# A change to a kernel

A Trainium2 kernel in raw Bass. Each change is traced through the code before it is run; then its result is given, and at the end why.

## The inputs

From the reference program:

~~~python
D_MODEL = 1024
BATCH = 1
SEQ = 1024
DEPTH = 1
DEC_BATCH = 8
DEC_SEQ = 8
PAST_LEN = 8192
PAGE_SIZE = 128
N_MEM = 256
MEM_HEADS = 4
MEM_DH = D_MODEL // MEM_HEADS
RET_HEADS = 4
RET_W = D_MODEL // 2
RET_DV = RET_W // RET_HEADS
RET_DK = RET_DV // 2
RET_QK = RET_HEADS * RET_DK
RET_CHUNK = 128
ROPE_BASE = 10000.0
RWKV_N = 64
RWKV_W = D_MODEL - RET_W
RWKV_HEADS = RWKV_W // RWKV_N
LORA_W = 64
LORA_A = 64
LORA_G = 128
LNX_EPS = 64e-5
N_RET_COLS = 2 * RET_QK + 2 * RET_W
N_RWKV_COLS = 3 * RWKV_W + LORA_W + LORA_A + LORA_G
N_IN_COLS = N_RET_COLS + N_RWKV_COLS
N_GROUPS = 4
EXP_PER_GROUP = 8
N_EXPERTS = N_GROUPS * EXP_PER_GROUP
TOP_K = 2
D_EXPERT = D_MODEL // 2
MOE_BLOCK = 128
EPS = 1e-6
kernel_name = 'hymba_retnet_rwkv7_hmoe_step'
~~~

The reference program's inputs, by name, type and shape:

~~~text
x_prompt: float32 [1, 1024, 1024]
x_sample: float32 [8, 8, 1024]
mem_prompt: float32 [1, 256, 1024]
state_ret: float32 [1, 8, 4, 64, 128]
state_rwkv: float32 [1, 8, 8, 64, 64]
state_shift: float32 [1, 8, 1792]
cache_mem_k: float32 [1, 8, 256, 4, 256]
cache_mem_v: float32 [1, 8, 256, 4, 256]
g_mix: float32 [1, 1024]
w_in: float32 [1, 1024, 3328]
ret_gn: float32 [1, 512]
rwkv_mu: float32 [1, 1792]
rwkv_w0: float32 [1, 512]
rwkv_w2: float32 [1, 64, 512]
rwkv_a0: float32 [1, 512]
rwkv_a2: float32 [1, 64, 512]
rwkv_g2: float32 [1, 128, 512]
rwkv_k_k: float32 [1, 512]
rwkv_k_a: float32 [1, 512]
rwkv_r_k: float32 [1, 8, 64]
rwkv_lnx_w: float32 [1, 512]
rwkv_lnx_b: float32 [1, 512]
w_out: float32 [1, 1024, 1024]
g_mem_q: float32 [1, 1024]
g_mem_kv: float32 [1, 1024]
w_mq: float32 [1, 1024, 1024]
w_mk: float32 [1, 1024, 1024]
w_mv: float32 [1, 1024, 1024]
w_mo: float32 [1, 1024, 1024]
g_ffn: float32 [1, 1024]
w_group_router: float32 [1, 1024, 4]
b_group_router: float32 [1, 4]
w_expert_router: float32 [1, 1024, 32]
b_expert_router: float32 [1, 32]
w_e_gate: float32 [1, 32, 1024, 512]
w_e_up: float32 [1, 32, 1024, 512]
w_e_down: float32 [1, 32, 512, 1024]
g_final: float32 [1024]
~~~

## The kernel

This version passes the check below. Parts that the changes do not touch are left out, as marked.

~~~python
from contextlib import ExitStack
import numpy as np
import concourse.bass as bass
from concourse import mybir
ALU = mybir.AluOpType
ACT = mybir.ActivationFunctionType
AX = mybir.AxisListType
F32 = mybir.dt.float32
I32 = mybir.dt.int32
U32 = mybir.dt.uint32
P = 128
D = 1024
KC = D // P
SEQ = 1024
DB, DS = 8, 8
NS = DB * DS
NT = SEQ // P
TILES = NT + 1
ROWS = TILES * P
PAST = 8192
NMEM, MH, MDH = 256, 4, 256
# ... lines 22 to 29 left out
NG, EPG = 4, 8
NE = NG * EPG
# ... lines 32 to 118 left out
def wide_row(ap, n):
    return ap.rearrange("(a n) -> a n", a=1).broadcast_to([P, n])
# ... lines 121 to 126 left out
        self.ident, self.i64 = sb("ident", [P, P]), sb("i64", [P, WN])
        self.lev = sb("lev", [P, LEVELS + 1, CH])
        self.mset = sb("mset", [P, 2, 4, P])
        self.after = sb("after", [P, P])
# ... lines 131 to 133 left out
        rows = {"rwkv_r_k": d["rwkv_r_k"][0].rearrange("h n -> (h n)")}
# ... lines 135 to 139 left out
def phase_project(core, PS, odd_hi, odd_lo, w, mx):
    nc, d, sem = core.nc, core.dram, core.sem
    S_ = lambda n: sem("pj_" + n)
# ... lines 143 to 146 left out
    W, HALF, BUFS, MB = 512, KC // 2, 5, 3
# ... lines 148 to 161 left out
    with ExitStack() as ctx:
# ... lines 163 to 174 left out
        with nc.Block() as block:
            @block.sync
            def _(sp):
# ... lines 178 to 186 left out
                def load_x(t):
                    if t >= 2:
                        sp.wait_ge(S_("squares"), t - 1)
                    sp.dma_start(x[:, t % 2], d["x"][t * P:(t + 1) * P, :]).then_inc(S_(f"x_loaded{t % 2}"), 16)
# ... lines 191 to 222 left out
                def load_constants():
                    sp.wait_ge(S_("w_split"), KC * NCH)
                    sp.wait_ge(S_("projected"), TILES * (NCH - 1))
                    with nc.allow_non_contiguous_dma(reason="small rows, once"):
                        for dst, src in mx.constants(d):
                            sp.dma_start(dst, src).then_inc(S_("mixer_consts"), 16)
# ... lines 229 to 283 left out
            def _(v):
                lk = Steps(v, S_("dve_own"))
                def w_low(c, k):
                    n = CHUNKS[c][1]
                    v.wait_ge(S_("w_high"), KC * c + k + 1)
                    src = piece(c, k // HALF)[:, k % HALF * n:(k % HALF + 1) * n]
                    v.scalar_tensor_tensor(w_lo[c % 2][:, k, 0:n], src, g[:, k:k + 1], as_f32(w_hi[c % 2][:, k, 0:n]), ALU.mult, ALU.subtract).then_inc(S_("w_split"), 1)
# ... lines 291 to 295 left out
                def shares(c, t, src, cols):
# ... lines 297 to 308 left out
                    v.scalar_tensor_tensor(out[0:r, n % BUFS, 0:width], src, rstd, pm[0:r, b, 0:width], ALU.mult, ALU.subtract).then_inc(S_("dve_evicted"), 1)
                def evict(c, t):
# ... lines 311 to 314 left out
                    src = PS[:, n % 8, 0:width]
# ... lines 316 to 325 left out
                v.wait_ge(S_("g_loaded"), 16)
# ... lines 327 to 356 left out
            def _(po):
                po.memset(expo[:], -0.5).then_inc(S_("expo"), 1)
                po.wait_ge(S_("expo"), 1)
                for t in range(TILES):
                    po.wait_ge(S_("squares"), t + 1)
                    po.tensor_scalar(st[:, t, 1:2], st[:, t, 0:1], 1.0 / D, EPS, ALU.mult, ALU.add).then_inc(S_("ms"), 1)
# ... lines 363 to 374 left out
            def _(act):
                def w_high(c, k):
# ... lines 377 to 380 left out
                    src = piece(c, k // HALF)[:, k % HALF * n:(k % HALF + 1) * n]
                    act.activation(w_hi[c % 2][:, k, 0:n], src, ACT.Copy, scale=g[:, k:k + 1]).then_inc(S_("w_high"), 1)
# ... lines 383 to 399 left out
                act.dma_start(g[:], d["g_mix"]).then_inc(S_("g_loaded"), 16)
                act.dma_start(ss[:], d["state_shift"]).then_inc(S_("mu_loaded"), 16)
                act.dma_start(mus[:], d["mu_rows"]).then_inc(S_("mu_loaded"), 16)
                act.dma_start(mu[:], wide_row(d["rwkv_mu"][0], NRW)).then_inc(S_("mu_loaded"), 16)
                act.wait_ge(S_("g_loaded"), 16)
# ... lines 405 to 456 left out
def phase_mixers(core, PS, mx):
# ... lines 458 to 465 left out
    with ExitStack() as ctx:
        sb = lambda n, s, t=F32: ctx.enter_context(nc.sbuf_tensor("mx_" + n, s, t))
        pin, rope, vec, wa, g2, ident, i64 = mx.pin, mx.rope, mx.vec, mx.wa, mx.g2, mx.ident, mx.i64
        lev, mset, after, chunk, dbias, cdec, seq, kdec = mx.lev, mx.mset, mx.after, mx.chunk, mx.dbias, mx.cdec, mx.seq, mx.kdec
# ... lines 470 to 491 left out
        S, St = sb("S", [P, RP, RDV]), sb("St", [P, RP, RDV])
# ... lines 493 to 502 left out
        rows = [slice(0, CH), slice(CH, P)]
# ... lines 504 to 514 left out
        S_ = lambda n: sem("mx_" + n)
        before = lambda i, l, g: 2 * (LEVELS - 1) * i + 2 * (l - 1) + g
# ... lines 517 to 519 left out
        with nc.Block() as block:
            @block.sync
            def _(sp):
# ... lines 523 to 544 left out
                def store_ret(i):
                    sp.wait_ge(S_("o_r_ready"), i + 1)
                    sp.dma_start(d["mixed"][i * P:(i + 1) * P, 0:RW], o_r[:]).then_inc(S_("o_r_stored"), 16)
                def store_rwkv(i):
                    sp.wait_ge(S_("o_w_ready"), i + 1)
                    sp.dma_start(d["mixed"][i * P:(i + 1) * P, RW:D], o_w[:]).then_inc(S_("o_w_stored"), 16)
# ... lines 551 to 1011 left out
            def _(pe):
# ... lines 1013 to 1078 left out
                def turn(i):
                    pe.wait_ge(S_("operands"), i + 1)
                    if i >= 1:
                        pe.wait_ge(S_("U_ready"), 2 * i)
                    for n, t in enumerate((A_, B_, R_, K_)):
                        if n == 2 and i >= 1:
                            pe.wait_ge(S_("y_copied"), i)
                        for m in range(HP):
                            ins = pe.transpose(PS[:, n, m * P:(m + 1) * P], stage[:, i % 2, t, m * P:(m + 1) * P], ident[:])
                        ins.then_inc(S_("turned"), 1)
# ... lines 1089 to 1098 left out
                def retention_sample_out():
                    r = slice(0, NS)
                    pe.wait_ge(S_("oT_ready"), 1)
                    for m in range(RP):
                        for q in range(PR):
                            h = 2 * m + q
                            mm(PS[r, 5, hv[h]], oT[:, (q * RP + m) * NS:(q * RP + m + 1) * NS], ident[:], stop=False)
# ... lines 1106 to 1234 left out
                def pair(i):
                    j = i + 1
                    turn(i)
# ... lines 1238 to 1273 left out
                for m in range(HP):
                    for b in range(DB):
                        ins = pe.transpose(PS[:, m, b * WN:(b + 1) * WN], Sv[:, b, 2 * m:2 * m + 2, :].rearrange("p h k -> p (h k)"), ident[0:WN, 0:WN])
# ... lines 1277 to 1283 left out
                turn(NT)
# ... lines 1285 to 1298 left out
                for m in range(HP):
                    mm(PS[r, 5, m * P:(m + 1) * P], AU(m, 0), ident[:], start=m == 0, stop=False)
                for m in range(HP):
                    mm(PS[r, 4, m * P:(m + 1) * P], AU(m, 1), ident[:], start=m == 0, stop=False)
# ... lines 1303 to 1337 left out
                for m in range(HP):
                    ins = pe.transpose(PS[0:WN, 4, m * P:(m + 1) * P], U[:, 2 * NT % 3, m, :], ident[:])
                ins.then_inc(S_("U_turns"), 1)
def phase_attention(core, PS, routed, raw, gate_hi, first_rows, ident):
    nc, d, sem = core.nc, core.dram, core.sem
    S_ = lambda n: sem("at_" + n)
    F32R = mybir.dt.float32r
    NR = NG + NE
    SC = MDH ** -0.5
    MT = NMEM // P
    RING, PIECE = 3, 2
    NPC = KC // PIECE
    WK, WV, W_OUT, WQ, WO = range(5)
    NAMES = ("w_mk", "w_mv", "w_out", "w_mq", "w_mo")
    HB, CLEARS = 3, 5
    with ExitStack() as ctx:
        sb = lambda n, s, t=F32: ctx.enter_context(nc.sbuf_tensor("at_" + n, s, t))
        x_hi, x_lo = sb("x_hi", [P, KC, D], F32R), sb("x_lo", [P, KC, D], F32R)
        with ExitStack() as first:
            y_hi, y_lo = [first.enter_context(nc.sbuf_tensor("at_" + n, [P, KC, D], F32R)) for n in ("y_hi", "y_lo")]
        slots = sb("slots", [P, DB, MT, D])
        Vm = sb("v", [P, MT, D])
# ... lines 1360 to 1368 left out
        O, tmp = sb("O", [P, 2, TILES, NG, EPG]), sb("tmp", [P, 2, TILES, NE])
        M, before = sb("M", [P, TILES, NE]), sb("before", [P, TILES + 1, NE])
        s = sb("s", [P, 12, TILES])
        og, tg, sel = sb("og", [P, TILES, NG]), sb("tg", [P, TILES, NG]), sb("sel", [P, TILES, EPG, NG])
        el, te, o1, o2 = [sb(n, [P, TILES, EPG]) for n in ("el", "te", "o1", "o2")]
        fold, gc = sb("fold", [P, NS]), sb("gc", [P, KC])
        sb("rest", [P, 3 * 2 * KC * P - 32 - (NS + KC + 2 * P + NCNT + 2 * TILES + PAIRS * (CAP + NE) + 4 * TILES * NE + (2 * TILES + 1) * NE + 12 * TILES + 2 * TILES * NG
                                         + TILES * EPG * NG + 4 * TILES * EPG)])
        h = sb("h", [P, HB, D])
        sb("ident_home", [P, P])
        rows = sb("rows", [P, D])
        gf, wr = sb("gf", [P, D]), sb("wr", [P, KC, NR])
        br, L, st = sb("br", [P, NR]), sb("L", [P, TILES, NR]), sb("st", [P, 32])
        gkv, g, expo = sb("gkv", [P, KC]), sb("g", [P, KC]), sb("expo", [P, 2])
        with ExitStack() as first:
            ring = first.enter_context(nc.sbuf_tensor("at_ring", [P, RING, PIECE, D], F32))
        qT, p = sb("qT", [P, KC, P]), sb("p", [P, MH, NMEM])
        bT, hn = sb("bT", [P, KC, P]), sb("hn", [P, D])
# ... lines 1387 to 1392 stand in the diff
        two = lambda b: PS[:, b:b + 2, :].rearrange("p a (c t) -> p (a c) t", t=P)
        flat2 = lambda b: PS[:, b:b + 2, :].rearrange("p a n -> p (a n)")
        piece = lambda a, j: NPC * a + j
# ... lines 1396 to 1408 left out
        with nc.Block(no_gpsimd_drain=True) as block:
            @block.sync
            def _(sp):
                def load_piece(a, j):
                    n = piece(a, j)
                    if n >= RING:
                        sp.wait_ge(S_("split"), n - RING + 1)
# ... lines 1416 to 1424 stand in the diff
                    sp.dma_start(h[:, t % HB], d["x"][t * P:(t + 1) * P, :]).then_inc(S_(f"h_loaded{t % HB}"), 16)
                def store_h1(t):
                    sp.wait_ge(S_("h1_ready"), t + 1)
# ... lines 1428 to 1433 left out
                    n = TILES + i
                    sp.wait_ge(S_("h2_ready"), i + 1)
                    sp.dma_start(d["h2"][i * P:(i + 1) * P, :], h[:, n % HB]).then_inc(S_(f"h_stored{n % HB}"), 16)
# ... lines 1437 to 1473 stand in the diff
                    store_h1(t)
                    if t == 0:
                        sp.wait_ge(S_("v_ready"), MT)
                        sp.dma_start(d["out_mv"].rearrange("(p m) n -> p m n", m=MT), Vm[:]).then_inc(S_("mv_stored"), 16)
                    if t + 3 < TILES:
                        load_mixed(t + 3)
                        load_x(t + 3)
                    if 1 <= t <= 3:
                        load_piece(WO, t - 1)
                    if t + 3 >= TILES:
                        load_h1(t + 3 - TILES)
                def load_values(gq):
                    sp.wait_ge(S_("keys_used"), gq + 1)
                    for b in range(4 * gq, 4 * gq + 4):
                        sp.dma_start(slots[:, b], d["cache_mem_v"][0, b].rearrange("(p m) h n -> p m (h n)", m=MT)).then_inc(S_(f"values{b}"), 16)
                for i in range(NT):
                    if i == NT - 1:
# ... lines 1491 to 1496 left out
                    if i < CLEARS:
                        lo, hi = NE + NOVER * i // CLEARS, NE + NOVER * (i + 1) // CLEARS
                        sp.dma_start(d["blocks"][lo * P:hi * P, :], d["zero_row"][0:1, 0:D].broadcast_to([(hi - lo) * P, D])).then_inc(S_("blocks_cleared"), 16)
                    if i == NT - 2:
# ... lines 1501 to 1503 left out
                        for dst, src in ((strict[:], d["upper"]), (cnt_c[:], d["count"]), (valid[:], d["valid"]), (token[:], d["token"]), (fold[:], d["i64"])):
                            sp.dma_start(dst, src).then_inc(S_("tables"), 16)
                sp.wait_ge(S_("routed"), NT)
                sp.dma_start(wr[:], d["w_router"]).then_inc(S_("router_s"), 16)
# ... lines 1508 to 1519 left out
            def _(po):
# ... lines 1521 to 1527 left out
                def sample_queries():
# ... lines 1529 to 1532 left out
                    for hd in range(MH):
                        dst = qz[:, 2 * hd:2 * hd + 2, :].rearrange("p c (b x) -> p c b x", x=MH * DS)[:, :, :, hd * DS:(hd + 1) * DS]
                        po.tensor_copy(dst, qT[:, 2 * hd:2 * hd + 2, 0:NS].rearrange("p c (b t) -> p c b t", t=DS)).then_inc(S_("qz"), 1)
# ... lines 1536 to 1549 left out
                for b in range(2):
                    po.indirect_dma_start(xg[:, b], None, d["hn"], bass.IndirectOffsetOnAxis(ap=slot_tok[:, b:b + 1], axis=0)).then_inc(landed[b], 16)
            @block.vector
            def _(v):
                lk = Steps(v, S_("dve"))
                def low(a, j):
                    n = piece(a, j)
                    lo, hi = home[a % 2][1], home[a % 2][0]
                    v.wait_ge(S_("high"), n + 1)
                    ks = slice(PIECE * j, PIECE * (j + 1))
                    if a != WQ:
                        v.tensor_tensor(lo[:, ks, :], ring[:, n % RING], as_f32(hi[:, ks, :]), ALU.subtract).then_inc(S_("split"), 1)
                        return
                    for k in range(PIECE):
                        c = PIECE * j + k
                        ins = v.scalar_tensor_tensor(lo[:, c, :], ring[:, n % RING, k], g[:, c:c + 1], as_f32(hi[:, c, :]), ALU.mult, ALU.subtract)
                    ins.then_inc(S_("split"), 1)
                def mean_square(src, scratch, sums, out):
# ... lines 1568 to 1573 stand in the diff
                    v.wait_ge(S_("mem_high"), m + 1)
                    v.tensor_tensor(a_lo[:, m], Vm[:, m].rearrange("p (c t) -> p c t", t=P), as_f32(a_hi[:, m]), ALU.subtract).then_inc(S_("memT"), 1)
                def keys_turned(m):
                    v.wait_ge(S_("k_turned"), m + 1)
# ... lines 1578 to 1593 left out
                def front(i):
# ... lines 1595 to 1598 left out
                    else:
                        v.wait_ge(S_("mix_turned"), TILES)
# ... lines 1601 to 1612 left out
                def maxima(i, n, bank):
# ... lines 1614 to 1617 left out
                    src = PS[:, bank:bank + 2, :].rearrange("p a (b m) -> p (a b) m", m=NMEM)[:, 0:n, :]
                    lk(v.tensor_reduce(st[:, 12:12 + n], src, AX.X, ALU.max))
# ... lines 1620 to 1634 left out
                def logits(i):
                    v.wait_ge(S_("routed"), i + 1)
                    v.tensor_tensor(L[:, i], PS[:, lg_bank(i), 0:NR], br[:], ALU.add).then_inc(S_("lg_ready"), 1)
                def back_sum(i):
# ... lines 1639 to 1644 left out
                    mean_square(h[:, n % HB], hn[:], st[:, 29:30], ms_c(1)).then_inc(S_("back_ms"), 1)
                def sample_sum():
# ... lines 1647 to 1654 left out
                    v.tensor_tensor(rows[:], h[:, SB], gf[:], ALU.mult).then_inc(S_("h2_gained"), 1)
                def sample_logits():
                    v.wait_ge(S_("routed"), TILES)
                    v.wait_ge(S_("back_rstd"), TILES)
                    v.scalar_tensor_tensor(L[0:NS, NT], PS[0:NS, lg_bank(NT), 0:NR], rstd_c(1)[0:NS], br[0:NS], ALU.mult, ALU.add).then_inc(S_("lg_ready"), 1)
                def back_row(i):
# ... lines 1661 to 1663 left out
                    v.scalar_tensor_tensor(hn[:].rearrange("p (c q) -> p q c", c=KC), by_row(h[:, n % HB]), rstd_c(1), by_row(gf[:]),
# ... lines 1665 to 1668 left out
                def pick(dst, src, best, t, n):
                    lk(red(best, src, AX.X, ALU.max))
                    lk(tt(t, src, bc(best.unsqueeze(2), NT, n), ALU.is_equal))
                    lk(tt(t, t, bc(desc[:, 0:n].unsqueeze(1), NT, n), ALU.mult))
                    lk(red(s[:, 11, 0:NT], t, AX.X, ALU.max))
                    lk(tt(dst, t, bc(s[:, 11, 0:NT].unsqueeze(2), NT, n), ALU.is_equal))
                def prompt_choices():
# ... lines 1676 to 1679 left out
                    gl = L[:, pr, 0:NG]
                    pick(og[:, pr], gl, s[:, 0, pr], tg[:, pr], NG)
                    tt(tg[:, pr], gl, bc(s[:, 0, pr].unsqueeze(2), NT, NG), ALU.subtract).then_inc(S_("g_shift"), 1)
                    lk(tt(sel[:, pr], L[:, pr, NG:NR].rearrange("p t (g e) -> p t e g", g=NG), bc(og[:, pr].unsqueeze(2), NT, EPG, NG), ALU.mult))
# ... lines 1684 to 1688 left out
                    for k, o in enumerate((o1, o2)):
                        ins = tt(O[:, k, pr], bc(og[:, pr].unsqueeze(3), NT, NG, EPG), bc(o[:, pr].unsqueeze(2), NT, NG, EPG), ALU.mult)
# ... lines 1691 to 1722 left out
                def pick_one(dst, src, best, t, n, scale=None):
                    top = s[:, 11, NT:TILES]
                    lk(red(best, src, AX.X, ALU.max))
                    lk(v.scalar_tensor_tensor(t, src, best, desc[:, 0:n], ALU.is_equal, ALU.mult))
                    lk(red(top, t, AX.X, ALU.max))
                    if scale is None:
                        return v.tensor_scalar(dst, t, top, None, ALU.is_equal)
                    return v.tensor_scalar(dst, t, top, scale, ALU.is_equal, ALU.mult)
                def sample_places():
                    at = lambda j: s[:, j, NT:TILES]
                    gl = L[:, NT, 0:NG]
                    v.wait_ge(S_("lg_ready"), TILES)
                    lk(pick_one(og[:, NT], gl, at(0), tg[:, NT], NG, valid[:, NT:TILES]))
                    v.tensor_scalar(tg[:, NT], gl, at(0), None, ALU.subtract).then_inc(S_("g_shift"), 1)
                    lk(tt(sel[:, NT], L[:, NT, NG:NR].rearrange("p (g e) -> p e g", g=NG), bc(og[:, NT].unsqueeze(1), EPG, NG), ALU.mult))
# ... lines 1738 to 1741 left out
                    for k, o in enumerate((o1, o2)):
                        ins = tt(O[:, k, NT], bc(og[:, NT].unsqueeze(2), NG, EPG), bc(o[:, NT].unsqueeze(1), NG, EPG), ALU.mult)
# ... lines 1744 to 1758 left out
                    lk(ins)
                    red(expert[:, :, NT:TILES], tmp[:, :, NT:TILES], AX.X, ALU.add)
                    v.wait_ge(S_("table"), 1)
# ... lines 1762 to 1783 stand in the diff
                keys_turned(1)
                low(WQ, 2)
                v.wait_ge(S_("wv_used"), NPC)
                v.wait_ge(S_("mem_rstd"), 1)
                v.tensor_scalar(Vm[:, 0], flat2(0), st[:, 8:9], None, ALU.mult).then_inc(S_("v_ready"), 1)
                mix_low(0)
                low(WQ, 3)
                mix_low(1)
                v.wait_ge(S_("consts"), 16 * 5)
                for t in range(TILES):
                    add_mix(t)
                    if t + 2 < TILES:
                        mix_low(t + 2)
                    if t == NT - 1:
                        h_low(0)
                        for j in range(3):
                            low(WO, j)
                h_low(1)
                low(WO, 3)
                front(0)
                front(1)
                for i in range(NT):
                    maxima(i, MH, 4)
                    if i >= 1:
                        back_row(i - 1)
# ... lines 1809 to 1830 left out
                for gq in range(2):
                    v.wait_ge(S_("os_high"), 4 * gq + 4)
                    for hd in range(MH):
                        dst = slice(gq * NS // 2, (gq + 1) * NS // 2)
                        low = slice(NS + gq * NS // 2, NS + (gq + 1) * NS // 2)
                        v.tensor_tensor(o_hi[:, 2 * hd:2 * hd + 2, low].rearrange("p c (b t) -> p c b t", t=DS), own_head(hd, (6, 2)[gq]),
                                        as_f32(o_hi[:, 2 * hd:2 * hd + 2, dst]).rearrange("p c (b t) -> p c b t", t=DS), ALU.subtract).then_inc(S_("os_low"), 1)
                prompt_places()
                v.wait_ge(S_("router_s"), 16 * 2)
                tt(wr[:], wr[:], bc(gc[:].unsqueeze(2), KC, NR), ALU.mult).then_inc(S_("wr_gained"), 1)
# ... lines 1841 to 1845 left out
            def _(act):
                def high(a, j):
                    n = piece(a, j)
                    hi = home[a % 2][0]
                    act.wait_ge(S_(f"raw{n % RING}"), 16 * (n // RING + 1))
                    if a == WO and j == NPC - 1:
                        act.wait_ge(S_("mix_out"), TILES)
                    elif a >= W_OUT:
                        act.wait_ge(S_(("wk_used", "wv_used", "w_out_used")[a - W_OUT]), j + 1)
                    if a != WQ:
                        act.copy(hi[:, PIECE * j:PIECE * (j + 1), :], ring[:, n % RING]).then_inc(S_("high"), 1)
                        return
                    for k in range(PIECE):
                        c = PIECE * j + k
                        ins = act.activation(hi[:, c, :], ring[:, n % RING, k], ACT.Copy, scale=g[:, c:c + 1])
                    ins.then_inc(S_("high"), 1)
# ... lines 1862 to 1864 left out
                def mix_high(t):
                    act.wait_ge(S_("mix_turned"), t + 1)
                    if t >= 2:
                        act.wait_ge(S_("mix_out"), t - 1)
                    else:
                        act.wait_ge(S_("wv_used"), NPC)
# ... lines 1871 to 1881 left out
                def query_rows(i):
# ... lines 1883 to 1886 left out
                    else:
                        act.wait_ge(S_("mix_turned"), TILES)
# ... lines 1889 to 1893 left out
                def query_turned(i):
# ... lines 1895 to 1897 left out
                    else:
                        act.wait_ge(S_("split"), NPC * 5)
# ... lines 1900 to 1914 left out
                    act.copy(bT[:], two(6)).then_inc(S_("pT"), 1)
                def o_high(i):
                    act.wait_ge(S_("valued"), i + 1)
# ... lines 1918 to 1938 stand in the diff
                act.wait_ge(S_("wv_used"), NPC)
                act.activation(Vm[:, 1], flat2(2), ACT.Copy, scale=st[:, 9:10]).then_inc(S_("v_ready"), 1)
                high(WQ, 3)
# ... lines 1942 to 1944 left out
                for j in range(3):
                    high(WO, j)
                h_high(1)
                high(WO, 3)
# ... lines 1949 to 1959 left out
                for gq in range(2):
# ... lines 1961 to 1966 left out
                    for hd in range(MH):
                        dst = slice(gq * NS // 2, (gq + 1) * NS // 2)
                        act.copy(o_hi[:, 2 * hd:2 * hd + 2, dst].rearrange("p c (b t) -> p c b t", t=DS), own_head(hd, (6, 2)[gq])).then_inc(S_("os_high"), 1)
# ... lines 1970 to 1980 left out
                act.activation(hn[:], h[:, SB], ACT.Square, scale=D ** -0.5, accum_out=st[:, 29:30]).then_inc(S_("s_square"), 1)
# ... lines 1982 to 1986 left out
                act.activation(hn[:].rearrange("p (c q) -> p q c", c=KC), by_row(rows[:]), ACT.Copy, scale=rstd_c(1)).then_inc(S_("hn_ready"), 1)
# ... lines 1988 to 1994 left out
            def turn(pe, src, bank):
                for c in range(KC):
                    ins = pe.transpose(PS[:, bank + c // 4, c % 4 * P:c % 4 * P + P], src[:, c * P:(c + 1) * P], ident[:])
                return ins
# ... lines 1999 to 2008 left out
                return ins
            @block.tensor
            def _(pe):
# ... lines 2012 to 2029 stand in the diff
                        pe.wait_ge(S_("h1_ready"), t - 1)
                    else:
                        pe.wait_ge(S_("v_ready"), MT)
                    for j in range(NPC):
                        if t == 0:
                            pe.wait_ge(S_("split"), piece(W_OUT, j) + 1)
                        ins = project(pe, W_OUT, j, 2 * (t % 2), a_hi[:, t % 2], a_lo[:, t % 2] if t < NT else None)
                        if t == TILES - 1 and j < NPC - 1:
                            ins.then_inc(S_("w_out_used"), 1)
                    return ins
                def turn_h(i):
# ... lines 2041 to 2046 left out
                    turn(pe, h[:, n % HB], h_bank(i)).then_inc(S_("h_turned"), 1)
                def queries(i):
                    par = (TILES + i) % 2
                    pe.wait_ge(S_("hT"), i + 1)
                    if i == 0:
                        pe.wait_ge(S_("h1_ready"), NT)
                        pe.wait_ge(S_("split"), NPC * WO)
                    elif i >= 2:
                        pe.wait_ge(S_("h2_ready"), i - 1)
                    for j in range(NPC):
                        ins = project(pe, WQ, j, 2, a_hi[:, par], a_lo[:, par] if i < NT else None)
                    ins.then_inc(S_("queried"), 1)
                def turn_q(i):
# ... lines 2060 to 2062 left out
                    turn(pe, rows, 4).then_inc(S_("q_turned"), 1)
# ... lines 2064 to 2070 left out
                def turn_p(i):
                    pe.wait_ge(S_("p_ready"), i + 1)
                    turn(pe, p[:].rearrange("p h m -> p (h m)"), 6).then_inc(S_("p_turned"), 1)
                def values(i):
                    pe.wait_ge(S_("pT"), i + 1)
                    for cc in range(KC):
                        for m in range(MT):
                            ins = pe.matmul(PS[:, 6 + cc // 4, cc % 4 * P:cc % 4 * P + P], Vm[:, m, cc * P:(cc + 1) * P], bT[:, cc // 2 * 2 + m, :],
                                            start=m == 0, stop=m == MT - 1)
                    ins.then_inc(S_("valued"), 1)
                def turn_hn(i):
                    pe.wait_ge(S_("hn_ready"), i + 1)
                    turn(pe, hn, hn_bank(i)).then_inc(S_("hn_turned"), 1)
                def router(i):
                    pe.wait_ge(S_("hnT"), i + 1)
                    for k in range(KC):
                        ins = pe.matmul(PS[:, lg_bank(i), 0:NR], hnT(i)[:, k, :], wr[:, k, :], start=k == 0, stop=k == KC - 1)
                    ins.then_inc(S_("routed"), 1)
                def attend(i):
                    if i == 0:
                        pe.wait_ge(S_("split"), NPC * 5)
# ... lines 2092 to 2097 left out
                    for j in range(NPC):
# ... lines 2099 to 2116 left out
                def sample_values(gq, between=None):
# ... lines 2118 to 2124 left out
                    for hf in range(2):
                        if hf and between is not None:
                            between()
                        for m in range(MT):
                            for b in batches:
                                ins = pe.matmul(PS[strip(b), (2, 4)[gq] + hf, :], bT[:, gq * MT + m, strip(b)], slots[:, b, m, hf * 512:hf * 512 + 512],
                                                start=m == 0, stop=m == MT - 1)
                    ins.then_inc(S_("os_done"), 1)
                def turn_outputs(gq):
                    pe.wait_ge(S_("os_rows"), gq + 1)
                    turn(pe, rows, (6, 2)[gq]).then_inc(S_("os_turned"), 1)
                def turn_residual():
                    pe.wait_ge(S_("os_rows"), 2)
                    for c in range(KC):
                        ins = pe.matmul(PS[:, 4, c * NS:(c + 1) * NS], h[0:NS, SB, c * P:(c + 1) * P], ident[0:NS, 0:NS], start=c == 0, stop=False)
# ... lines 2140 to 2146 left out
                def sample_router():
                    pe.wait_ge(S_("wr_gained"), 1)
                    pe.wait_ge(S_("h2T"), 1)
                    for k in range(KC):
                        ins = pe.matmul(PS[0:NS, lg_bank(NT), 0:NR], bT[:, k, 0:NS], wr[:, k, :], start=k == 0, stop=k == KC - 1)
# ... lines 2152 to 2162 left out
                    pe.matmul(counts, ones[:], M[:, NT], start=False, stop=True)
                prompt_pairs = [k * TILES + t for k in range(2) for t in range(NT)]
                sample_pairs = [k * TILES + NT for k in range(2)]
                def table(pairs):
# ... lines 2167 to 2177 stand in the diff
                memory(WV, 1)
                turn_keys(0)
                memory(WV, 2)
# ... lines 2181 to 2184 left out
                for t in range(TILES):
                    output(t).then_inc(S_("mix_out"), 1)
                    if t + 2 < TILES:
                        turn_mixed(t + 2)
                    if t == NT - 1:
                        turn_h(0)
                turn_h(1)
                queries(0)
                pe.wait_ge(S_("consts"), 16 * 5)
                turn_q(0)
                for i in range(NT):
                    scores(i)
                    queries(i + 1)
                    if i >= 1:
                        turn_hn(i - 1)
# ... lines 2200 to 2208 left out
                for gq in range(2):
                    for m in range(MT):
                        ins = pe.transpose(PS[:, 7, (gq * MT + m) * P:(gq * MT + m + 1) * P], p[:, gq, m * P:(m + 1) * P], ident[:])
# ... lines 2212 to 2234 left out
def phase_experts(core, PS, routed, raw, over_raw, over_at, split, first_rows, ident, final):
    nc, d, sem = core.nc, core.dram, core.sem
    S_ = lambda n: sem("ex_" + n)
# ... lines 2238 to 2241 left out
    with ExitStack() as ctx:
# ... lines 2243 to 2248 left out
        sb("xg_home", [P, 2, D])
# ... lines 2250 to 2259 left out
        e32, of, df = sb("e32", [P, 5, NE]), sb("of", [P, NOVER]), sb("df", [P, 2, PAIRS])
# ... lines 2261 to 2264 left out
        rows = [P if t < NT else NS for t in range(TILES)]
# ... lines 2266 to 2274 left out
        e, h, y = sb("e", [P, DE]), sb("h", [P, DE]), sb("y", [P, 2, D])
# ... lines 2276 to 2294 left out
        def turn_rows(pe, bf):
            for c in range(KC):
                ins = pe.transpose(PS[:, c // 4, c % 4 * P:c % 4 * P + P], xg[:, bf, c * P:(c + 1) * P], ident[:])
            return ins
        def turn_h(pe):
            for c in range(HC):
                ins = pe.transpose(PS[:, HT, c * P:(c + 1) * P], h[:, c * P:(c + 1) * P], ident[:])
# ... lines 2302 to 2311 left out
        with nc.Block() as block:
            @block.sync
            def _(sp):
# ... lines 2315 to 2341 left out
                sp.dma_start(g_rows[:], wide_row(d["g_final"], D)).then_inc(S_("h_rows"), 16)
# ... lines 2343 to 2351 left out
                def store(t, src, done, count):
                    sp.wait_ge(S_(done), count)
                    dst = d["y_p"][t * P:(t + 1) * P, :] if t < NT else d["y_s"]
                    sp.dma_start(dst, src[0:rows[t], t]).then_inc(S_("stored"), 16)
# ... lines 2356 to 2362 left out
            def _(po):
                def gather(n, bf):
# ... lines 2365 to 2367 left out
                    po.indirect_dma_start(xg[:, bf], None, d["hn"], bass.IndirectOffsetOnAxis(ap=idx[:, bf:bf + 1], axis=0)).then_inc(S_(f"rows{bf}"), 16)
# ... lines 2369 to 2375 left out
                def over(j):
# ... lines 2377 to 2381 left out
                    po.indirect_dma_start(xg[:, 0], None, d["hn"], bass.IndirectOffsetOnAxis(ap=idx[:, 0:1], axis=0)).then_inc(S_("ov_rows"), 16)
# ... lines 2383 to 2398 left out
            def _(pe):
# ... lines 2400 to 2411 left out
                def down_piece(n, j):
# ... lines 2413 to 2415 left out
                    for k in range(2):
                        c = 2 * (j - 4) + k
                        for hf in range(2):
                            cols = slice(k * D + hf * 512, k * D + hf * 512 + 512)
# ... lines 2420 to 2458 left out
                for c in range(KC):
                    ins = pe.transpose(PS[:, c // 4, c % 4 * P:c % 4 * P + P], xg[:, 0, c * P:(c + 1) * P], ident[:])
# ... lines 2461 to 2471 left out
                def over(j):
# ... lines 2473 to 2490 left out
                    for hf in range(2):
                        for c in range(HC):
                            ins = pe.matmul(PS[:, OUT + hf, :], hT[:, c, :], over_raw[:, 4 + c // 2, c % 2 * D + hf * 512:c % 2 * D + hf * 512 + 512],
# ... lines 2494 to 2509 left out
            def _(v):
                def low(j, count, n=None):
                    v.wait_ge(S_("w_high"), count)
                    w = home(j, n)
                    v.tensor_tensor(w_lo(w), raw[:, j], as_f32(w_hi(w)), ALU.subtract).then_inc(S_("w_split"), 1)
# ... lines 2515 to 2627 left out
                for n, t in enumerate(ON_PE):
                    for k in range(2):
                        v.tensor_scalar(dg[:, n, k, :], ident[:], comb[:, k, t:t + 1], None, ALU.mult).then_inc(S_("dg"), 1)
# ... lines 2631 to 2663 left out
            def _(act):
                def high(j, loads, free=None, n=None):
                    act.wait_ge(S_(f"w{j}"), 16 * loads)
                    if free is not None:
                        act.wait_ge(S_("w_used"), free)
                    act.copy(w_hi(home(j, n)), raw[:, j]).then_inc(S_("w_high"), 1)
# ... lines 2670 to 2739 left out
                def square(t):
# ... lines 2741 to 2744 left out
                    act.activation(y2[0:rows[t], t], sum_of(t), ACT.Square, scale=D ** -0.5, accum_out=st[0:rows[t], t, 0:1]).then_inc(S_("squares"), 1)
# ... lines 2746 to 2761 left out
def build(nc, dram):
    with ExitStack() as ctx:
        core = Core(nc, ctx, dram)
        PS = ctx.enter_context(nc.psum_tensor("banks", [P, 8, 512], F32))
        F32R = mybir.dt.float32r
        with ExitStack() as mixing:
# ... lines 2768 to 2771 left out
            mx = MixerInputs(lambda n, s, t=F32: mixing.enter_context(nc.sbuf_tensor("mx_" + n, s, t)))
# ... lines 2773 to 2779 left out
        with ExitStack() as weights:
            of = lambda n, s, t=F32R: weights.enter_context(nc.sbuf_tensor("ex_" + n, s, t))
# ... lines 2782 to 2786 left out
            ident = of("ident", [P, P], F32)
        first = xg, [nc.alloc_semaphore(name=f"first_rows{b}") for b in range(2)]
        phase_attention(core, PS, routed, raw, split[2], first, ident)
        core.end_phase_but_pool(nc.alloc_semaphore(name="attention_cleared"))
# ... lines 2791 to 2850 left out
~~~

## The check

Each version is built for the chip and then run in the instruction-level simulator with its race detector on. The run must end, and the outputs must be finite and agree with the reference within bounds. A version can fail by a data race, a semaphore race, a deadlock, NaN or inf, wrong values, a read of memory that it has not written, or a refusal by the build. The simulator fills memory that was never written with NaN and refuses most reads of bytes that still belong to an earlier tile.

## Change 1, to the kernel above

~~~diff
--- before.py
+++ after.py
@@ -1387,6 +1387,7 @@
         sb("o_pad", [P, 8])
         o_hi, o_lo = sb("o_hi", [P, KC, P], F32R), sb("o_lo", [P, KC, P], F32R)
         mem = mk = h[:, 0:MT]
+        mixed_in = lambda t: hn if t % 2 else rows
         qz = Vm[:].rearrange("p m (c t) -> p (m c) t", c=MH)
         as_f32 = lambda ap: ap.bitcast(F32)
         home = ((x_hi, x_lo), (y_hi, y_lo))
@@ -1416,9 +1417,9 @@
                     src = d[NAMES[a]][0].rearrange("(c p) n -> p c n", p=P)[:, PIECE * j:PIECE * (j + 1), :]
                     sp.dma_start(ring[:, n % RING], src).then_inc(S_(f"raw{n % RING}"), 16)
                 def load_mixed(t):
-                    if t:
-                        sp.wait_ge(S_("mix_turned"), t)
-                    sp.dma_start(rows[:], d["mixed"][t * P:(t + 1) * P, :]).then_inc(S_("mixed_loaded"), 16)
+                    if t >= 2:
+                        sp.wait_ge(S_("mix_turned"), t - 1)
+                    sp.dma_start(mixed_in(t)[:], d["mixed"][t * P:(t + 1) * P, :]).then_inc(S_(f"mixed_loaded{t % 2}"), 16)
                 def load_x(t):
                     if t >= HB:
                         sp.wait_ge(S_(f"h_stored{t % HB}"), 16 * (t // HB))
@@ -1437,37 +1438,37 @@
                 def store_hn(i):
                     sp.wait_ge(S_("hn_ready"), i + 1)
                     sp.dma_start(d["hn"][i * P:(i + 1) * P, :], hn[:]).then_inc(S_("hn_stored"), 16)
-                sp.dma_start(mem, d["mem_prompt"][0].rearrange("(p m) n -> p m n", m=MT)).then_inc(S_("mem_loaded"), 16)
+                sp.dma_start(ident[:], d["ident"]).then_inc(S_("ident_loaded"), 16)
+                for m in range(MT):
+                    sp.dma_start(mem[:, m], d["mem_prompt"][0].rearrange("(p m) n -> p m n", m=MT)[:, m]).then_inc(S_(f"mem_loaded{m}"), 16)
                 load_piece(WK, 0)
-                sp.dma_start(ident[:], d["ident"]).then_inc(S_("small"), 16)
-                sp.dma_start(gkv[:], d["g_mem_kv"]).then_inc(S_("small"), 16)
-                sp.dma_start(g[:], d["g_mem_q"]).then_inc(S_("small"), 16)
+                sp.dma_start(gkv[:], d["g_mem_kv"]).then_inc(S_("gkv_loaded"), 16)
                 load_piece(WK, 1)
                 load_piece(WK, 2)
+                load_piece(WK, 3)
+                sp.dma_start(g[:], d["g_mem_q"]).then_inc(S_("g_loaded"), 16)
                 load_mixed(0)
+                load_mixed(1)
                 load_x(2)
-                load_piece(WK, 3)
                 for j in range(NPC):
                     load_piece(WV, j)
+                for j in range(NPC):
+                    load_piece(W_OUT, j)
+                sp.wait_ge(S_("k_ready"), MT)
+                sp.dma_start(d["out_mk"].rearrange("(p m) n -> p m n", m=MT), mk).then_inc(S_("mk_stored"), 16)
+                for j in range(NPC):
+                    load_piece(WQ, j)
+                sp.wait_ge(S_("mk_stored"), 16)
+                sp.wait_ge(S_("k_turned"), MT)
+                load_x(0)
+                load_x(1)
+                load_mixed(2)
                 with nc.allow_non_contiguous_dma(reason="small"):
                     for dst, src in [(wr[:, :, 0:NG], d["w_group_router"][0].rearrange("(p c) n -> p c n", p=P)),
                                      (wr[:, :, NG:NR], d["w_expert_router"][0].rearrange("(p c) n -> p c n", p=P)),
                                      (br[:, 0:NG], wide_row(d["b_group_router"][0], NG)), (br[:, NG:NR], wide_row(d["b_expert_router"][0], NE)),
                                      (gf[:], wide_row(d["g_ffn"][0], D))]:
                         sp.dma_start(dst, src).then_inc(S_("consts"), 16)
-                for j in range(NPC):
-                    load_piece(W_OUT, j)
-                sp.wait_ge(S_("k_ready"), MT)
-                sp.dma_start(d["out_mk"].rearrange("(p m) n -> p m n", m=MT), mk).then_inc(S_("mk_stored"), 16)
-                for j in range(3):
-                    load_piece(WQ, j)
-                sp.wait_ge(S_("mk_stored"), 16)
-                sp.wait_ge(S_("k_turned"), MT)
-                load_x(0)
-                load_x(1)
-                load_piece(WQ, 3)
-                load_mixed(1)
-                load_mixed(2)
                 for t in range(TILES):
                     if t == TILES - 1:
                         load_piece(WO, 3)
@@ -1568,6 +1569,7 @@
                     lk(v.tensor_tensor_reduce(scratch, src, src, 1.0, 0.0, ALU.mult, ALU.add, sums))
                     return v.tensor_scalar(out, sums, 1.0 / D, EPS, ALU.mult, ALU.add)
                 def mem_turned(m):
+                    v.wait_ge(S_("gkv_loaded"), 16)
                     v.wait_ge(S_("mem_turned"), m + 1)
                     v.tensor_tensor(Vm[:, m].rearrange("p (c t) -> p c t", t=P), two(2 * m), gkv[:].unsqueeze(2).to_broadcast([P, KC, P]), ALU.mult).then_inc(S_("mem_gained"), 1)
                 def mem_low(m):
@@ -1762,22 +1764,22 @@
                     v.tensor_copy(slot_tok[:], PS[:, TABLE, 0:NE]).then_inc(S_("slots_known"), 1)
                     v.wait_ge(S_("exps_s"), 1)
                     weights(slice(NT, TILES), tg[:, NT:TILES])
-                v.wait_ge(S_("mem_loaded"), 16)
+                mem_turned(0)
+                mem_turned(1)
+                low(WK, 0)
+                mem_low(0)
+                mem_low(1)
+                low(WK, 1)
                 for m in range(MT):
                     lk(v.tensor_tensor_reduce(kT[:, 4 * m:4 * m + 4].rearrange("p c n -> p (c n)"), mem[:, m], mem[:, m], 1.0, 0.0, ALU.mult, ALU.add, st[:, 10 + m:11 + m]))
                 v.tensor_scalar(st[:, 6:8], st[:, 10:12], 1.0 / D, EPS, ALU.mult, ALU.add).then_inc(S_("mem_ms"), 1)
-                v.wait_ge(S_("small"), 16 * 3)
-                for m in range(MT):
-                    mem_turned(m)
-                low(WK, 0)
-                for m in range(MT):
-                    mem_low(m)
-                for j in range(1, NPC):
+                for j in range(2, NPC):
                     low(WK, j)
                 for j in range(NPC):
                     low(WV, j)
                 for j in range(NPC):
                     low(W_OUT, j)
+                v.wait_ge(S_("g_loaded"), 16)
                 low(WQ, 0)
                 keys_turned(0)
                 low(WQ, 1)
@@ -1918,21 +1920,21 @@
                     if i:
                         act.wait_ge(S_("attended"), i)
                     act.copy(o_hi[:], two(6)).then_inc(S_("o_high"), 1)
-                for j in range(2):
-                    high(WK, j)
-                act.wait_ge(S_("small"), 16 * 3)
+                high(WK, 0)
                 for m in range(MT):
                     mem_high(m)
-                for j in range(2, NPC):
+                for j in range(1, NPC):
                     high(WK, j)
                 for j in range(NPC):
                     high(WV, j)
-                for j in range(NPC):
+                for j in range(NPC - 1):
                     high(W_OUT, j)
                 act.wait_ge(S_("mem_rstd"), 1)
                 for m in range(MT):
                     act.wait_ge(S_("wk_used"), NPC)
                     act.activation(mk[:, m], flat2(4 + 2 * m), ACT.Copy, scale=st[:, 8 + m:9 + m]).then_inc(S_("k_ready"), 1)
+                high(W_OUT, NPC - 1)
+                act.wait_ge(S_("g_loaded"), 16)
                 for j in range(3):
                     high(WQ, j)
                 mix_high(0)
@@ -2012,18 +2014,20 @@
                 def memory(a, j):
                     pe.wait_ge(S_("split"), piece(a, j) + 1)
                     for m in range(MT):
+                        if a == WK and j == 0:
+                            pe.wait_ge(S_("memT"), m + 1)
                         ins = project(pe, a, j, (4 if a == WK else 0) + 2 * m, a_hi[:, m], a_lo[:, m])
                     ins.then_inc(S_("wk_used" if a == WK else "wv_used"), 1)
                 def turn_keys(m):
                     pe.wait_ge(S_("k_ready"), MT)
                     turn(pe, mk[:, m], 4 + 2 * m).then_inc(S_("k_turned"), 1)
                 def turn_mixed(t):
-                    pe.wait_ge(S_("mixed_loaded"), 16 * (t + 1))
+                    pe.wait_ge(S_(f"mixed_loaded{t % 2}"), 16 * (t // 2 + 1))
                     if t < 2:
                         pe.wait_ge(S_("kT"), t + 1)
                     else:
                         pe.wait_ge(S_("mixT"), t - 1)
-                    turn(pe, rows, 4 + 2 * (t % 2)).then_inc(S_("mix_turned"), 1)
+                    turn(pe, mixed_in(t), 4 + 2 * (t % 2)).then_inc(S_("mix_turned"), 1)
                 def output(t):
                     pe.wait_ge(S_("mixT"), t + 1)
                     if t >= 2:
@@ -2167,11 +2171,10 @@
                     for i in pairs:
                         ins = pe.matmul(PS[:, TABLE, 0:NE], at_slot[:, i, :], of_block[:, i, :], start=i == prompt_pairs[0], stop=i == sample_pairs[1])
                     return ins
-                pe.wait_ge(S_("mem_loaded"), 16)
-                pe.wait_ge(S_("small"), 16 * 3)
+                pe.wait_ge(S_("ident_loaded"), 16)
                 for m in range(MT):
+                    pe.wait_ge(S_(f"mem_loaded{m}"), 16)
                     turn(pe, mem[:, m], 2 * m).then_inc(S_("mem_turned"), 1)
-                pe.wait_ge(S_("memT"), MT)
                 for j in range(NPC):
                     memory(WK, j)
                 memory(WV, 0)
~~~

### Trace

1. Hunks in order.
   - Names: `mixed_in` gives `hn` for odd t and `rows` for even t.
   - `load_mixed`: waits `mix_turned` >= t-1 from t=2, writes `mixed_in(t)`, and increments `mixed_loaded0/1`.
   - Sync prologue: ident first, mem in two DMAs, `small` split into `ident_loaded`, `gkv_loaded` and `g_loaded`. `load_mixed(1)` moves up before `load_x(2)`, WQ 3 moves before the `mk_stored` wait, and the consts move last.
   - `mem_turned`: adds the `gkv_loaded` wait.
   - Vector prologue: the mean square of mem moves after `low(WK, 1)`, and a `g_loaded` wait precedes `low(WQ, 0)`.
   - Scalar prologue: `mem_high` follows `high(WK, 0)`, and `high(W_OUT, 3)` follows the two `mk` writes.
   - Tensor: per-m `memT` waits, parity waits in `turn_mixed`, and per-m `mem_loaded` waits.

2. Ident and mem on the tensor queue. `pe.wait_ge(S_("ident_loaded"), 16)` and `mem_loaded{m}` >= 16 precede each `turn(pe, mem[:, m], 2 * m)`. Each of these semaphores has one DMA, so 16 means that all of its data landed. Both inputs are covered.

3. Does the mean square read `mem` before it lands? The plain wait was removed from the vector queue. `mem_turned(0)` and `mem_turned(1)` run first and wait for `mem_turned` >= 1 and 2. The tensor engine increments it after waiting for `mem_loaded0` and `mem_loaded1`. The order carries over through those waits.

4. Can the scalar engine overwrite `mem` with `mk` while the vector engine still reads it? The write comes after `act.wait_ge(S_("mem_rstd"), 1)`. The producer of `mem_rstd` is left out, but the name and the `mem_ms` increment after the reductions point to a chain that starts there. The tensor reads of `mem` come before `wk_used` = 4 on its own queue. No fault is visible here.

5. `memT` in `memory(WK, 0)`: for m=0 the wait is 1, for m=1 it is 2. Later pieces and WV come after both on the same queue. WK uses banks 4 to 7, while the mem transposes used banks 0 to 3. WV reuses banks 0 to 3 only after `memT` = 2, and that follows the vector reads in `mem_turned(m)`.

6. Gains: `gkv` is read in `mem_turned(m)` after `gkv_loaded` 16. `g` is read in `low(WQ, ...)` and in `high(WQ, ...)`, each after a `g_loaded` wait. Both tensors are covered.

7. Deadlock on the sync queue. WK 3 (n=3) waits for `split` >= 1, WV 0..3 for 2..5, W_OUT for 6..9, and WQ 0..3 for 10..13.
   - `k_ready` = 2 needs `wk_used` 4 and `high(W_OUT, 0..2)`, whose pieces 8, 9 and 10 were issued earlier.
   - WQ 3 needs `split` 13, which is `low(WQ, 0)`. That needs WQ 0 (already issued) and `wv_used` >= 1.
   - `load_mixed(2)` waits for `mix_turned` >= 1, and that turn needs mixed 0 and `kT` >= 1.

   No printed edge points back to a load that is still to be issued.

8. Counts for mixed. Parity 0 receives t=0,2,4,6,8 and waits for 16*(t//2+1) = 16,32,48,64,80. Parity 1 receives t=1,3,5,7 and waits for 16,32,48,64. The load of t+2 waits for `mix_turned` >= t+1, which follows the wait for load t. Two DMAs are therefore never in flight on one of these semaphores.

9. Who owns the bytes of `hn` when mixed 1 is loaded? `ring` is allocated inside `with ExitStack() as first:`, which closes at once. Its bytes are then free for `qT`, `p`, `bT`, `hn`, `o_pad`, `o_hi` and `o_lo`. `ring` holds 3*2*1024 = 6144 fp32 per partition. In allocation order `qT` takes 0..1023, `p` 1024..2047, `bT` 2048..3071 and `hn` 3072..4095. Ring slot 1 is 2048..4095, so `hn` is `ring[:, 1, 1]`.

10. Could `hn` lie outside `ring`? The printed sizes in bytes per partition:
    - `x_hi` and `x_lo`: 65536
    - `slots`: 65536, the same as the closed `y_hi` and `y_lo` together
    - `Vm`: 8192
    - the group padded by `rest`: 6112*4 = 24448
    - `h`: 12288
    - `ident_home`: 512
    - `rows` and `gf`: 8192
    - `wr`, `br`, `L`, `st`: 1152+144+1296+128 = 2720
    - `gkv`, `g`, `expo`: 72
    - `ring`: 24576

    The running sums are 131072, 139264, 163712, 176000, 176512, 184704, 187424, 187496 and 212072. The Trainium skill's SBUF page leaves about 208 KiB usable, 212992 bytes. The 920 bytes left cannot hold the 4096 of `hn`. The overlay is required even before any left-out tensor is counted.

11. Run the sync queue over slot 1. `load_piece(WK, 1)` writes `ring[:, 1]` with no wait. WK 2 goes to slot 2. WK 3 waits only for `split` >= 1, which is `low(WK, 0)`. Then `load_mixed(0)` writes `rows`, and `load_mixed(1)` has t=1, so `if t >= 2` is false: its DMA into `hn` goes out with no wait.

12. What orders that write against piece 1? The WK 1 DMA signals `raw1`, which sync never waits for, and `split` = 1 covers only piece 0. The Trainium skill's DMA page says that DMAs from one engine or queue are not ordered and only the completion semaphore orders them. So two writes to `ring[:, 1, 1]` are unordered. The readers `act.copy(hi[...], ring[:, n % RING])` in `high(WK, 1)` and `low(WK, 1)` for `split` = 2 are unordered with the mixed write as well.

13. The conflict continues. WV 0 (n=4) loads slot 1 after `split` >= 2, with no wait on `mixed_loaded1`. W_OUT 3 is n=11, slot 1, and WQ 2 is n=14, slot 2. `turn_mixed(1)` reads `hn` after the keys are turned, when slot 1 has held pieces 4, 7, 10 and 13. Mixed rows 128..255 would therefore be weight rows. Later odd loads (t=3) also fall while WO pieces use the ring.

14. Before the change mixed rows went only to `rows`, which is allocated before `ring` and apart from it. The printed prologue thus had no load into `hn` during the weight stream; the fault belongs to the new destination.

15. Weighing. The semaphore renames and the moved waits close. The `hn` destination shares bytes with live ring slot 1, and no edge orders the first overlap. Wrong values and corrupted weights would follow, but the race detector should meet the unordered DMA write against the WK 1 DMA or its readers first. The forecast is a data race.

Verdict before the run: it fails with a data race (chance of passing: 4 in 100).

### Result

The version failed with a data race.

~~~text
RaceCondition: Single-core race (core 0)
WRITE(at_hn) without proper synchronization with prior op READ(at_ring) which is DVE instruction #705, but this WRITE is only synchronized with DVE instructions through #702. The current op is SDMA packets on HWDGE queue of SP (qSPDynamicHW) engines 0,1,2,3,4,5,6,7,8,9,10,11,12,13,14,15 (#287 on engine 0).
Prior Instruction I-10182 : DVE TensorTensor wait:S[at_high]>=2 out=[dt.float32r@at_x_lo_set+2048:[[8192, 128], [1, 2048]]] in=[dt.float32@at_ring_set+2048:[[6144, 128], [1, 2048]], dt.float32@at_x_hi_set+2048:[[8192, 128], [1, 2048]]] op=AluOpType.subtract  update:S[at_split]++1
Current Instruction I-9917 :  SP DMACopy out=[dt.float32@at_hn_set:[[1024, 128], [1, 1024]]] in=[dt.float32@mixed_set+131072:[[1024, 128], [1, 1024]]] queue=qSPDynamicHW mode=Copy oob_is_err=True cce_op=AluOpType.bypass single_packet=False ant_dge_precooked=True  update:S[at_mixed_loaded1]+=16
~~~

## Trying a fix

Steps 9 to 12 found this fault. The message shows the `at_hn` write signalling `mixed_loaded1` against DVE #705, the `low(WK, 1)` read of `ring` slot 1, ordered only through #702. Odd rows need bytes outside `ring`: `gf`, with its gain loaded after the last odd turn.

~~~diff
--- before.py
+++ after.py
@@ -1388,5 +1388,5 @@
         o_hi, o_lo = sb("o_hi", [P, KC, P], F32R), sb("o_lo", [P, KC, P], F32R)
         mem = mk = h[:, 0:MT]
-        mixed_in = lambda t: hn if t % 2 else rows
+        mixed_in = lambda t: gf if t % 2 else rows
         qz = Vm[:].rearrange("p m (c t) -> p (m c) t", c=MH)
         as_f32 = lambda ap: ap.bitcast(F32)
@@ -1468,5 +1468,5 @@
                                      (wr[:, :, NG:NR], d["w_expert_router"][0].rearrange("(p c) n -> p c n", p=P)),
                                      (br[:, 0:NG], wide_row(d["b_group_router"][0], NG)), (br[:, NG:NR], wide_row(d["b_expert_router"][0], NE)),
-                                     (gf[:], wide_row(d["g_ffn"][0], D))]:
+                                     ]:
                         sp.dma_start(dst, src).then_inc(S_("consts"), 16)
                 for t in range(TILES):
@@ -1482,4 +1482,7 @@
                     if 1 <= t <= 3:
                         load_piece(WO, t - 1)
+                    if t == NT - 2:
+                        sp.wait_ge(S_("mix_turned"), NT)
+                        sp.dma_start(gf[:], wide_row(d["g_ffn"][0], D)).then_inc(S_("consts"), 16)
                     if t + 3 >= TILES:
                         load_h1(t + 3 - TILES)
@@ -1792,5 +1795,5 @@
                 low(WQ, 3)
                 mix_low(1)
-                v.wait_ge(S_("consts"), 16 * 5)
+                v.wait_ge(S_("consts"), 16 * 4)
                 for t in range(TILES):
                     add_mix(t)
@@ -1803,4 +1806,5 @@
                 h_low(1)
                 low(WO, 3)
+                v.wait_ge(S_("consts"), 16 * 5)
                 front(0)
                 front(1)
~~~

`gf` lies outside `ring` and adds no bytes. Its gain load waits for `mix_turned` 8, after the turn of mixed 7, and the printed readers come after the new wait for 80. The vector wait for 64 counts the four earlier loads, and the fifth likely follows it through `h1_ready` 7. The risk is a left-out early wait for `consts` 80, or a left-out use of `gf`, or a second fault from the reordered prologue. Chance of passing: 80 in 100.

The patched version passed the check.

The pass confirms that moving odd rows out of `ring` removes the race; it was not run on a chip. The patch cures the fault and keeps the two-buffer prefetch, but gives up the early load of the `gf` gain. The tensor wait on `consts` for 80 now also waits for that late load before `turn_q(0)`; 64 would cover `wr`. The fifth increment's order through `h1_ready` was a guess at left-out lines. No hunk was tested alone.

## Why change 1 failed

A write through a new tensor to bytes released by a closed `ExitStack` must be ordered against every read and write of those bytes through the old tensor, and may not come between a write through the old tensor and the reads that need it; for a DMA write against another engine's reads, waits must give that order. The rule comes from the code and the message. Before the change, `load_mixed` wrote only `rows` and waited for every earlier turn. A chip could give wrong values: by the Trainium skill's page on DMA bandwidth and descriptors, a shared queue does not order the WK 1 and mixed loads either (not run).

The trace in hindsight. Steps 9, 11 and 12 decided it.

Step 13 is false in "W_OUT 3 is n=11, slot 1": 11 % 3 = 2, so it is slot 2. Slot 1 takes n = 1, 4, 7, 10, 13, 16 and 19.

Step 10 recounts to 212072 and 920. Step 4 rested on the left-out producer of `mem_rstd`; the patched version passed with that order unchanged. The first result settles that `hn` and slot 1 overlap; the later overwrites of step 13 were never reached by a run.

To carry over. When a load moves earlier or gets a new destination, and a closed `ExitStack` released the bytes it writes, add up the offsets of the tensors allocated after the close, and find what orders each read and write of those bytes through the old tensor against the new write.
